# A change to a kernel

A Trainium2 kernel in raw Bass. Each change is traced through the code before it is run; then its result is given, and at the end why.

## The inputs

From the reference program:

~~~python
D_MODEL = 1024
BATCH = 1
SEQ = 256
DEPTH = 1
DEC_BATCH = 8
DEC_SEQ = 1
PAST_LEN = 2048
PAGE_SIZE = 128
N_META = 16
CONV_WIDTH = 31
D_CONV = D_MODEL
N_RET_HEADS = 4
RET_DK = D_MODEL // N_RET_HEADS
RET_DV = 2 * RET_DK
D_QK = N_RET_HEADS * RET_DK
D_V = N_RET_HEADS * RET_DV
CHUNK = 128
ROPE_BASE = 10000.0
N_GROUPS = 4
EXPERTS_PER_GROUP = 4
N_EXPERTS = N_GROUPS * EXPERTS_PER_GROUP
TOP_K_INNER = 2
D_EXPERT = D_MODEL // 2
EPS = 1e-6
D_IN = 2 * D_CONV + 2 * D_QK + 2 * D_V + 2 * D_MODEL
kernel_name = 'hybrid_conv_retention_hmoe_step'
_drawn_inputs = setup_inputs
def setup_inputs(seed: int = 0) -> dict:
    key = jax.random.key(seed)
    ks = jax.random.split(key, 32)
    def nrm(k, shape, scale):
        return jax.random.normal(k, shape, jnp.float32) * scale
    L = DEPTH
    return {
        'x_prompt': nrm(ks[0], (BATCH, SEQ, D_MODEL), 1.0),
        'x_sample': nrm(ks[1], (DEC_BATCH, DEC_SEQ, D_MODEL), 1.0),
        'state_ret': nrm(ks[2], (L, DEC_BATCH, N_RET_HEADS, RET_DK, RET_DV), 0.5),
        'state_conv': nrm(ks[3], (L, DEC_BATCH, CONV_WIDTH - 1, D_CONV), 0.5),
        'meta_tokens': nrm(ks[4], (N_META, D_MODEL), 1.0),
        'norm_mix_g': 1.0 + nrm(ks[5], (L, D_MODEL), 0.02),
        'w_in': nrm(ks[6], (L, D_MODEL, D_IN), D_MODEL ** -0.5),
        'b_gates': nrm(ks[7], (L, 2 * D_MODEL), 0.02),
        'conv_w': nrm(ks[8], (L, CONV_WIDTH, D_CONV), CONV_WIDTH ** -0.5),
        'conv_b': nrm(ks[9], (L, D_CONV), 0.02),
        'conv_ln_g': 1.0 + nrm(ks[10], (L, D_CONV), 0.02),
        'conv_ln_b': nrm(ks[11], (L, D_CONV), 0.02),
        'w_conv_out': nrm(ks[12], (L, D_CONV, D_MODEL), D_CONV ** -0.5),
        'ret_gn_g': 1.0 + nrm(ks[13], (L, D_V), 0.02),
        'w_ret_out': nrm(ks[14], (L, D_V, D_MODEL), D_V ** -0.5),
        'w_o': nrm(ks[15], (L, D_MODEL, D_MODEL), D_MODEL ** -0.5),
        'norm_ffn_g': 1.0 + nrm(ks[16], (L, D_MODEL), 0.02),
        'w_coarse': nrm(ks[17], (L, D_MODEL, N_GROUPS), D_MODEL ** -0.5),
        'b_coarse': nrm(ks[18], (L, N_GROUPS), 0.01),
        'w_fine': nrm(ks[19], (L, D_MODEL, N_EXPERTS), D_MODEL ** -0.5),
        'b_fine': nrm(ks[20], (L, N_EXPERTS), 0.01),
        'w_gate_e': nrm(ks[21], (L, N_EXPERTS, D_MODEL, D_EXPERT), D_MODEL ** -0.5),
        'w_up_e': nrm(ks[22], (L, N_EXPERTS, D_MODEL, D_EXPERT), D_MODEL ** -0.5),
        'w_down_e': nrm(ks[23], (L, N_EXPERTS, D_EXPERT, D_MODEL), D_EXPERT ** -0.5),
        'norm_final_g': 1.0 + nrm(ks[24], (D_MODEL,), 0.02),
    }
def setup_inputs(seed=0):
    import zlib
    import numpy as np
    out = dict(_drawn_inputs(seed))
    spreads = {}
    factors = {'b_gates': 8.0,
     'conv_ln_g': 19.187,
     'conv_ln_b': 18.75,
     'ret_gn_g': 21.54,
     'b_coarse': 22.365,
     'b_fine': 31.529,
     'norm_final_g': 7.822,
     'norm_ffn_g': 5.113}
    for name, (base, spread) in spreads.items():
        noise = np.random.default_rng([zlib.crc32(name.encode()), seed]).standard_normal(out[name].shape)
        drawn = base * np.exp(spread * noise) if base else spread * noise
        out[name] = __import__('jax').numpy.asarray(drawn.astype(out[name].dtype))
    for name, factor in factors.items():
        out[name] = (out[name] * factor).astype(out[name].dtype)
    return out
~~~

## The kernel

This version passes the check below. Parts that the changes do not touch are left out, as marked.

~~~python
import concourse.bass as bass
from concourse import mybir
from contextlib import ExitStack
import numpy as np
D = 1024
KT = D // 128
SEQ, NMETA, NSAMP = 256, 16, 8
TP = NMETA + SEQ
T = TP + NSAMP
TOKENS = [(0, 128), (128, 128), (256, T - 256)]
NH, DK, DV = 4, 256, 512
ET = NH * DV // 128
CW = 31
PAD = CW - 1
# ... lines 15 to 26 left out
PAR = {}
_n = 0
for _name, _k in (("norm_mix", 8), ("b_gates", 16), ("conv_b", 8), ("ln_g", 8), ("ln_b", 8), ("gn_g", 16),
                  ("norm_ffn", 8), ("norm_final", 8)):
    PAR[_name] = _n
    _n += _k
# ... lines 33 to 43 stand in the diff
    c = np.ones((128, NMCON), np.float32)
    i = np.arange(128)
    c[:, 0:128] = i[:, None] < i[None, :]
    c[:, 256:384] = i[None, :]
    return c
def constants():
    c = np.zeros((128, NCON), np.float32)
    def put(name, a):
        at, k = CON[name]
        c[:, at:at + k] = a
# ... lines 54 to 63 left out
    for tt, (t0, n) in enumerate(TOKENS):
# ... lines 65 to 71 left out
    put("rank", np.tile(np.arange(4, 0, -1), (128, 1)))
# ... lines 73 to 91 left out
for _w, _u in enumerate(UNITS):
    FIRST.setdefault(_u[0], _w)
GLU, GRET = FIRST["glu_b"], FIRST["gret"]
EXTRA_END = GRET + 16
TILES = []
# ... lines 97 to 107 stand in the diff
        if s == "ret":
            if i % 2:
                add((("m", w), "A"))
        elif s in ("q", "k", "v", "glu_b"):
            add((("m", w), "A"))
        elif s == "gate_b" or s == "glu_a" or s in ("gret", "cout", "wo"):
# ... lines 114 to 123 stand in the diff
            k = w - GLU
            if k < NH:
                add((("score", k), "D"))
                add((("kt", k, 0), "A"))
                add((("kt", k, 1), "A"))
            if 1 <= k <= NH:
# ... lines 130 to 150 left out
    for tt in range(3):
        for hf in range(2):
# ... lines 153 to 181 left out
for _i, (_name, _f) in enumerate(TILES):
# ... lines 183 to 199 left out
SLOT, BEFORE, _last = {}, {}, {}
for _w in range(len(UNITS)):
    SLOT[_w] = _w % WS if _w < NMIX else (_w - NMIX) % ES
# ... lines 203 to 209 stand in the diff
    with ctx:
        def sb(name, shape, dt=f32):
            return ctx.enter_context(nc.sbuf_tensor(name, shape, dt))
# ... lines 213 to 223 stand in the diff
        raw = [sb(f"raw{i}", [128, 2048]) for i in range(WS)]
        w_hi = [sb(f"w_hi{i}", [128, 1024], f32r) for i in range(WS)]
        w_lo = [sb(f"w_lo{i}", [128, 1024], f32r) for i in range(WS)]
        sg = sb("sg", [128, 2, T])
        rstd = sb("rstd", [128, T])
        mixer = [("v_tok", [128, 3, NH * DV], f32), ("k_tok", [128, 2, 3, DK], f32), ("P", [128, 432], f32), ("osb", [128, DV], f32)]
        with ExitStack() as mx:
            def mo(sets):
                out, most = {}, 0
                for s in sets:
                    size = 0
                    with ExitStack() as inner:
                        for n, shape, dt in s:
                            out[n] = inner.enter_context(nc.sbuf_tensor(n, shape, dt))
                            size += -(-int(np.prod(shape[1:])) * 4 // 32) * 32
# ... lines 239 to 253 stand in the diff
            R6 = mo([[("qk", [128, 2, 2, T], f32)], [("gsq", [128, 4, T], f32)]])
            R7 = mo([[("rot", [128, 2, 2, T], f32)], [("tg", [128, 2, T], f32), ("gstd", [128, T], f32)]])
            R8 = mo([[("vT", [128, 2, T], f32)], [("S_out", [128, 2, DV], f32)]])
            vT, S_out = R8["vT"], R8["S_out"]
            qm = mx.enter_context(nc.sbuf_tensor("qm", [128, KT, NSAMP, NSAMP], f32))
# ... lines 259 to 293 left out
            sq1 = me.enter_context(nc.sbuf_tensor("sq1", [128, KT, T], f32))
        with ExitStack() as me:
            y_tok = me.enter_context(nc.sbuf_tensor("y_tok", [128, 3, D], f32))
# ... lines 297 to 309 stand in the diff
        def cst(name):
            at, k = CON[name]
            return con[:, at:at + k]
        ident = cst("ident")
# ... lines 314 to 320 stand in the diff
        Sp_stored = [sem(f"Sp_stored{i}") for i in range(2)]
        rows_stored, y_stored = sem("rows_stored"), sem("y_stored")
        hi_ready, lo_ready, unit_mid = sem("hi_ready"), sem("lo_ready"), sem("unit_mid")
        tile_ready = sem("tile_ready")
        act_freed, dve_freed = sem("act_freed"), sem("dve_freed")
        act_chain, dve_chain = sem("act_chain"), sem("dve_chain")
        S_used, S_scaled = sem("S_used"), sem("S_scaled")
        sig_ready, sq_ready, h_ready, hhi_ready, hlo_ready = (sem(n) for n in ("sig_ready", "sq_ready", "h_ready", "hhi_ready", "hlo_ready"))
        qk_ready, qm_ready, oc_ready, osq_ready, std_ready = (sem(n) for n in ("qk_ready", "qm_ready", "oc_ready", "osq_ready", "std_ready"))
        y_ready, yhi_ready, ylo_ready = sem("y_ready"), sem("yhi_ready"), sem("ylo_ready")
        m_ready, mhi_ready, mlo_ready = sem("m_ready"), sem("mhi_ready"), sem("mlo_ready")
        cc_ready, csq_ready, cz_ready, chi_ready, clo_ready, csig_ready = (sem(n) for n in ("cc_ready", "csq_ready", "cz_ready", "chi_ready", "clo_ready", "csig_ready"))
        conv_step, osb_ready, rot_ready, x2_ready = sem("conv_step"), sem("osb_ready"), sem("rot_ready"), sem("x2_ready")
        ex_ready, d_ready, member_ready, pos_ready, hthi_ready = (sem(n) for n in ("ex_ready", "d_ready", "member_ready", "pos_ready", "hthi_ready"))
        G_ready, Gc_ready, aThi_ready, yhi2_ready, ylo2_ready, sg2_ready, cslot_ready = (sem(n) for n in (
            "G_ready", "Gc_ready", "aThi_ready", "yhi2_ready", "ylo2_ready", "sg2_ready", "cslot_ready"))
        mcon_in, zero_ready = sem("mcon_in"), sem("zero_ready")
        fin_sq, fin_std, fin_h, fin_tile, fin_act, fin_dve = (sem(n) for n in ("fin_sq", "fin_std", "fin_h", "fin_tile", "fin_act", "fin_dve"))
        def bank(name):
            return banks[TILE[name][0] % BANKS]
        def seen(e, name):
            e.wait_ge(tile_ready, TILE[name][0] + 1)
        def evacuated(e, name):
            _, f, k = TILE[name]
            e.wait_ge(act_freed if f == "A" else dve_freed, k)
# ... lines 346 to 359 left out
        def weights_of(c):
# ... lines 361 to 363 left out
            if s in cols:
                at = cols[s] + un[1] * 128
                return A["w_in"][0].rearrange("(k p) n -> p k n", p=128)[:, :, at:at + 256], 8
            if s == "ret":
                at = un[1] // 2 * 128
                return A["w_ret_out"][0].rearrange("(k p) n -> p k n", p=128)[:, :, at:at + 128], 16
            if s in ("cout", "wo"):
                at = un[1] * 128
# ... lines 372 to 375 left out
            at = un[2] // 2 * 512
# ... lines 377 to 395 left out
        def dve_is_done(e):
            e.wait_ge(pos_ready, 1)
        block_1 = nc.Block()
# ... lines 399 to 411 stand in the diff
                src, k = weights_of(c)
                sp.dma_start(raw[c % WS][:, :].rearrange("p (k n) -> p k n", k=k), src).then_inc(raw_in[c % WS], 16)
            for c in range((NMIX + PER_ROUND) // 2):
                load_weights(c)
            dve_is_done(sp)
            def more(r):
                for c in range((NMIX + r * PER_ROUND) // 2, (NMIX + (r + 1) * PER_ROUND) // 2):
                    load_weights(c)
# ... lines 420 to 432 stand in the diff
                src = A["state_ret"][0, b:b + 2, h].rearrange("b (t p) e -> p b t e", p=128)
                for i in range(2):
                    pool.dma_start(S_ring[:, s % 2, i], src[:, i]).then_inc(S_in[s % 2], 16)
            def store(s):
                h, b = s // 4, s % 4 * 2
                dst = O["ret_sample"][0, b:b + 2, h].rearrange("b (t p) e -> p b t e", p=128)
                evacuated(pool, ("vb", s, 1))
                for i in range(2):
# ... lines 441 to 446 stand in the diff
                    for dt in range(2):
                        evacuated(pool, ("S", h, dt))
                        pool.dma_start(O["ret_prompt"][0, 0, h, dt * 128:(dt + 1) * 128, :], S_out[:, dt, :]).then_inc(Sp_stored[dt], 16)
# ... lines 450 to 458 left out
            pool.dma_start(mcon[:, :], C2).then_inc(mcon_in, 16)
            evacuated(pool, ("ut", 1))
            ut = utok[0:PAD + NSAMP, :, :].rearrange("p a b -> p (a b)")
            pool.dma_start(O["conv_prompt"][0, 0], ut[0:PAD, :]).then_inc(rows_stored, 16)
            pool.dma_start(O["conv_sample"][0, :, CW - 2, :], ut[PAD:PAD + NSAMP, :]).then_inc(rows_stored, 16)
        @block.scalar
        def _(act):
            n = {"chain": 0}
            def link(ins):
                n["chain"] += 1
                ins.then_inc(act_chain, 1)
                act.wait_ge(act_chain, n["chain"])
            def hi(w):
# ... lines 472 to 474 left out
                    act.wait_ge(raw_in[(w // 2) % WS], 16 * (w // 2 // WS + 1))
                if w in BEFORE:
                    unit_used(act, BEFORE[w])
# ... lines 478 to 510 stand in the diff
                hi(w + 2)
                if w > GRET and w <= GRET + 16:
                    f = w - 1 - GRET
                    act.wait_ge(y_ready, f + 1)
                    act.activation(on_hi[:, f, :], oT[:, f, :], ACT.Copy).then_inc(yhi_ready, 1)
                if w > FIRST["cout"] and w <= FIRST["cout"] + 8:
                    f = w - 1 - FIRST["cout"]
                    act.wait_ge(m_ready, f + 1)
                    act.activation(m_hi[:, f, :], yb[:, f, :], ACT.Copy).then_inc(mhi_ready, 1)
                if s in ("q", "k"):
# ... lines 521 to 524 left out
                    free(act.activation(qk[:, p % 2, i % 2, :], bank(("m", w))[:, 0:T], ACT.Copy,
                                        scale=1.0 if s == "q" else DK ** -0.5))
# ... lines 527 to 542 left out
                if s == "ret" and i % 2 == 1:
                    seen(act, ("m", w))
                    if i == 1:
                        act.wait_ge(ylo_ready, ET)
                    free(act.activation(yb[:, i // 2, :], bank(("m", w))[:, 0:T], ACT.Copy))
                if s == "gate_b":
# ... lines 549 to 551 left out
                    act.activation(sg[:, i % 2, :], bank(("m", w))[:, 0:T], ACT.Sigmoid,
                                   bias=par[:, PAR["b_gates"] + 8 + i:PAR["b_gates"] + 9 + i]).then_inc(sig_ready, 1)
                if s == "gate_a":
# ... lines 555 to 565 stand in the diff
                        act.wait_ge(qm_ready, 1)
                    if k < NH:
                        for tt in range(3):
                            nt = min(128, TP - TOKENS[tt][0])
# ... lines 570 to 573 left out
                            col = tt * DK if tt < 2 else 0
                            ins = act.activation(k_tok[0:nt, k % 2, tt, :], bank(nm)[0:nt, col:col + DK], ACT.Copy,
                                                 scale=kdecay[0:nt, tt, k:k + 1])
# ... lines 577 to 601 left out
                    if k >= 6 and (k - 6) % 4 == 0 and k <= 18:
# ... lines 603 to 606 left out
                        act.activation(gsq[:, :, :], oT[:, 4 * h:4 * h + 4, :], ACT.Square).then_inc(osq_ready, 1)
# ... lines 608 to 613 left out
                    if k in (20, 21):
                        q = k - 20
                        if q == 0:
                            act.wait_ge(Sp_stored[0], 16 * NH)
                            act.wait_ge(Sp_stored[1], 16 * NH)
                        seen(act, ("ut", q))
                        free(act.activation(utok[0:PAD + NSAMP, q, :], bank(("ut", q))[0:PAD + NSAMP, :], ACT.Copy))
                if GLU - 1 <= w < GRET - 1:
# ... lines 622 to 624 left out
                    act.activation(v, v, ACT.Copy, scale=GAMMA[s2 // 4]).then_inc(S_scaled, 1)
                if w == FIRST["cout"] - 4:
# ... lines 627 to 629 left out
                    act.activation(ln_sq[:, :, :], conv[:, :, :], ACT.Square).then_inc(csq_ready, 1)
# ... lines 631 to 633 left out
                if w == FIRST["cout"] - 2:
                    act.wait_ge(cz_ready, 1)
                    for f in range(KT):
                        g = par[:, PAR["ln_g"] + f:PAR["ln_g"] + f + 1]
                        b = par[:, PAR["ln_b"] + f:PAR["ln_b"] + f + 1]
                        act.activation(ln_sq[:, f, :], conv[:, f, :], ACT.Sigmoid, scale=g, bias=b).then_inc(csig_ready, 1)
                if w == FIRST["cout"] - 1:
                    for f in range(KT):
                        act.wait_ge(cz_ready, 2 + f)
                        act.activation(c_hi[:, f, :], conv[:, f, :], ACT.Copy).then_inc(chi_ready, 1)
            for k in range(2):
                evacuated(act, ("m", FIRST["wo"] + 4 * k + 3))
# ... lines 646 to 652 stand in the diff
            for tt, (t0, nt) in enumerate(TOKENS):
                for hf2 in range(2):
                    seen(act, ("ht", tt, hf2))
                    act.activation(h2t_hi[0:nt, tt, hf2 * 512:(hf2 + 1) * 512], bank(("ht", tt, hf2))[0:nt, :], ACT.Copy).then_inc(hthi_ready, 1)
# ... lines 657 to 660 left out
            def x_tiles(p, js, rd):
                for j in js:
                    seen(act, ("x", p, j, rd))
                    dst = (x_hi if j < 4 else x_lo)[p % 2]
                    src = bank(("x", p, j, rd))[:, :].rearrange("p (k e c) -> p e k c", k=2, e=2)
                    k = 2 * (j % 4)
                    free(act.activation(dst[:, :, k:k + 2, :], src, ACT.Copy))
            def experts_act(rd):
# ... lines 669 to 674 left out
                for e in range(NE + 1):
# ... lines 676 to 685 left out
                    if e > 0:
# ... lines 687 to 689 left out
                        act.activation(aT_hi[:, :, :], bank(("tr", e - 1, rd))[:, :].rearrange("p (k c) -> p k c", k=4),
                                       ACT.Copy).then_inc(aThi_ready, 1)
# ... lines 692 to 704 left out
                    if e > 0:
                        act.wait_ge(cslot_ready, n_e + e)
                        for j in range(2):
# ... lines 708 to 712 left out
                            act.activation(Y_hi[:, (e - 1) % YS, j * 512:(j + 1) * 512], bank(("dn", e - 1, j, rd))[:, :], ACT.Copy,
                                           scale=cslot[:, e - 1:e]).then_inc(yhi2_ready, 1)
# ... lines 715 to 718 left out
        def _(dve):
            n = {"chain": 0, "conv": 0, "u": -1}
            def link(ins):
                n["chain"] += 1
                ins.then_inc(dve_chain, 1)
                dve.wait_ge(dve_chain, n["chain"])
            def free(ins):
                ins.then_inc(dve_freed, 1)
            def lo(w):
# ... lines 728 to 730 left out
                dve.tensor_tensor(part_view(w_lo, w), raw_view(w), part_view(w_hi, w).bitcast(f32), ALU.subtract).then_inc(lo_ready, 1)
# ... lines 732 to 735 left out
            def conv_steps(k):
                for _ in range(k):
# ... lines 738 to 744 left out
                    w_t = cw[:, f, t:t + 1]
                    out, src = conv[:, f, 0:TP], u[:, f, t:t + TP]
                    if t == 0:
                        dve.tensor_scalar(out, src, w_t, par[:, PAR["conv_b"] + f:PAR["conv_b"] + f + 1],
                                          ALU.mult, ALU.add).then_inc(conv_step, 1)
                    else:
# ... lines 751 to 780 stand in the diff
                s, i = UNITS[w]
                lo(w + 2)
                if w > GRET and w <= GRET + 16:
                    f = w - 1 - GRET
                    dve.wait_ge(yhi_ready, f + 1)
                    dve.tensor_tensor(on_lo[:, f, :], oT[:, f, :], on_hi[:, f, :].bitcast(f32), ALU.subtract).then_inc(ylo_ready, 1)
                if w > FIRST["cout"] and w <= FIRST["cout"] + 8:
                    f = w - 1 - FIRST["cout"]
                    dve.wait_ge(mhi_ready, f + 1)
                    dve.tensor_tensor(m_lo[:, f, :], yb[:, f, :], m_hi[:, f, :].bitcast(f32), ALU.subtract).then_inc(mlo_ready, 1)
                if s in ("q", "k") and i % 2 == 1:
                    p = (0 if s == "q" else 4) + i // 2
                    dst = qT if s == "q" else kT
# ... lines 794 to 799 left out
                    dve.tensor_tensor(dst[:, i, :], rot[:, 1, 0, :], rot[:, 0, 1, :], ALU.add).then_inc(rot_ready, 1)
# ... lines 801 to 805 left out
                if s == "gret":
# ... lines 807 to 814 left out
                    dve.scalar_tensor_tensor(out=oT[:, i, :], in0=oT[:, i, :], scalar=g, in1=tg[:, i % 2, :],
                                             op0=ALU.mult, op1=ALU.mult).then_inc(y_ready, 1)
                if s == "gate_b":
                    evacuated(dve, ("m", FIRST["ret"] + 2 * i + 1))
                    dve.wait_ge(sig_ready, 16 + i + 1)
                    free(dve.tensor_tensor(yb[:, i, :], yb[:, i, :], sg[:, i % 2, :], ALU.mult))
                if s == "cout":
                    seen(dve, ("m", w))
                    evacuated(dve, ("m", FIRST["gate_a"] + i))
                    free(dve.tensor_tensor(ga[:, i, :], bank(("m", w))[:, 0:T], ga[:, i, :], ALU.mult))
# ... lines 825 to 840 stand in the diff
                        last = dve.tensor_tensor(v, v, wb, ALU.mult)
                    link(last)
                    sl = slice(4 * (w - 6), 4 * (w - 6) + 4)
                    link(dve.tensor_reduce(out=csamp[:, sl, :], in_=stT[:, sl, :].rearrange("p f (b t) -> p f b t", b=NSAMP),
                                      axis=AX.X, op=ALU.add))
                    for f in range(4 * (w - 6), 4 * (w - 6) + 4):
                        last = dve.tensor_scalar(csamp[:, f, :], csamp[:, f, :], par[:, PAR["conv_b"] + f:PAR["conv_b"] + f + 1],
                                                 None, ALU.add)
# ... lines 849 to 937 left out
            for tt, (t0, nt) in enumerate(TOKENS):
                for hf2 in range(2):
                    dve.wait_ge(hthi_ready, 2 * tt + hf2 + 1)
                    sl = slice(hf2 * 512, (hf2 + 1) * 512)
# ... lines 942 to 949 left out
            rank = cst("rank").rearrange("p (a k) -> p a k", a=1).broadcast_to([128, 3, 4])
# ... lines 951 to 1020 left out
            def experts_dve(rd):
# ... lines 1022 to 1030 left out
                for e in range(NE + 1):
# ... lines 1032 to 1058 left out
                    if e > 0:
                        for j in range(2):
# ... lines 1061 to 1065 left out
                            sl = slice(j * 512, (j + 1) * 512)
# ... lines 1067 to 1079 left out
        def _(pe):
            at = {"i": 0}
            def opened(name):
                i = TILE[name][0]
                assert i == at["i"], (name, TILES[at["i"]])
                at["i"] += 1
                if i >= BANKS:
                    evacuated(pe, TILES[i - BANKS][0])
                return banks[i % BANKS]
            def done(ins):
                ins.then_inc(tile_ready, 1)
            def passes(out, w, ks, x_hi, x_lo, k0=0, m=None, first=True, last=True):
                hi, lo = part_view(w_hi, w), part_view(w_lo, w)
                cols = slice(0, 128) if m is None else slice(m * 128, (m + 1) * 128)
                for k in range(ks):
                    for j, (a, b) in enumerate(((hi, x_hi), (hi, x_lo), (lo, x_hi))):
# ... lines 1096 to 1121 stand in the diff
                if s % 4 == 0 and h >= 1:
                    pe.wait_ge(osb_ready, h)
                for j in range(2):
                    smp = 2 * (s % 4) + j
                    for dt in range(2):
                        q = 32 * (2 * j + dt)
                        ins = pe.matmul(o_samp[q:q + NSAMP, :], qm[:, 2 * h + dt, smp, :], S_ring[:, s % 2, j, dt, :],
                                        start=s % 4 == 0, stop=s % 4 == 3)
                ins.then_inc(S_used, 1)
# ... lines 1131 to 1137 stand in the diff
                        pe.wait_ge(ylo_ready, ET - 1)
                    if i == 1:
                        pe.wait_ge(ylo_ready, ET)
                    if i % 2 == 0:
                        b = opened(("m", w + 1))
# ... lines 1143 to 1145 left out
                else:
                    xh, xl = h_hi, h_lo
                    if s == "cout":
                        xh, xl = c_hi, c_lo
                        if i == 0:
                            pe.wait_ge(clo_ready, KT)
                    if s == "wo":
                        xh, xl = m_hi, m_lo
                        if i == 0:
# ... lines 1155 to 1174 stand in the diff
                    b = opened(("vt", j))
                    for tt, (t0, nt) in enumerate(TOKENS):
                        ins = pe.transpose(b[0:nt, tt * 128:tt * 128 + 128], vT[:, j % 2, t0:t0 + nt], ident)
                    done(ins)
                if GLU <= w < EXTRA_END:
                    k = w - GLU
                    if k < NH:
# ... lines 1182 to 1184 left out
                        col = 0
# ... lines 1186 to 1201 left out
                    if 1 <= k <= NH:
# ... lines 1203 to 1205 left out
                        for et in range(4):
                            b = opened(("o", h, et))
                            col = 0
# ... lines 1209 to 1262 left out
                if w == FIRST["cout"] - 4:
                    pe.wait_ge(conv_step, KT * CW + 1)
# ... lines 1265 to 1267 left out
                    done(ins)
                if w == FIRST["cout"] - 3:
                    pe.wait_ge(csq_ready, 1)
                    b = opened(("lv",))
                    for f in range(KT):
# ... lines 1273 to 1282 stand in the diff
                for hf2 in range(2):
                    b = opened(("ht", tt, hf2))
                    for f in range(4):
                        ins = pe.transpose(b[0:nt, f * 128:(f + 1) * 128], h2f[:, 4 * hf2 + f, t0:t0 + nt], ident)
                    done(ins)
# ... lines 1288 to 1304 left out
            def gather(p, js, rd):
                pe.wait_ge(G_ready, rd * NE // 2 + p + 1)
                for j in js:
                    b = opened(("x", p, j, rd))
                    src = h2t_hi if j < 4 else h2t_lo
# ... lines 1310 to 1379 left out
        with nc.Block() as block_2:
            fin_banks = {("yt", tt, hf2): 1 + 2 * tt + hf2 for tt in range(3) for hf2 in range(2)}
            @block_2.scalar
            def _(act):
# ... lines 1384 to 1387 left out
                for tt, (t0, nt) in enumerate(TOKENS):
                    act.wait_ge(fin_tile, 2 + 2 * tt)
                    act.activation(y_tok[0:nt, tt, 0:512], banks[fin_banks[("yt", tt, 0)]][0:nt, :], ACT.Copy).then_inc(fin_act, 1)
            @block_2.vector
            def _(dve):
                dve.wait_ge(fin_std, 1)
                dve.reciprocal(rstd[:, :], rstd[:, :]).then_inc(fin_std, 1)
                dve.wait_ge(fin_std, 2)
                for f in range(KT):
                    g = par[:, PAR["norm_final"] + f:PAR["norm_final"] + f + 1]
                    dve.scalar_tensor_tensor(out=hfin[:, f, :], in0=xT[:, f, :], scalar=g, in1=rstd[:, :],
                                             op0=ALU.mult, op1=ALU.mult).then_inc(fin_h, 1)
                for tt, (t0, nt) in enumerate(TOKENS):
                    dve.wait_ge(fin_tile, 3 + 2 * tt)
                    dve.tensor_copy(y_tok[0:nt, tt, 512:1024], banks[fin_banks[("yt", tt, 1)]][0:nt, :]).then_inc(fin_dve, 1)
            @block_2.tensor
            def _(pe):
# ... lines 1405 to 1408 left out
                for tt, (t0, nt) in enumerate(TOKENS):
                    for hf2 in range(2):
                        b = banks[fin_banks[("yt", tt, hf2)]]
                        for f in range(4):
                            pe.wait_ge(fin_h, 4 * hf2 + f + 1)
# ... lines 1414 to 1416 left out
            def _(sp):
                n1 = 128 - NMETA
                sp.wait_ge(fin_act, 1)
                sp.wait_ge(fin_dve, 1)
                sp.dma_start(O["y_prompt"][0, 0:n1], y_tok[NMETA:128, 0, :]).then_inc(y_stored, 16)
                sp.wait_ge(fin_act, 2)
                sp.wait_ge(fin_dve, 2)
                sp.dma_start(O["y_prompt"][0, n1:n1 + 128], y_tok[:, 1, :]).then_inc(y_stored, 16)
                sp.wait_ge(fin_act, 3)
                sp.wait_ge(fin_dve, 3)
                sp.dma_start(O["y_prompt"][0, n1 + 128:SEQ], y_tok[0:16, 2, :]).then_inc(y_stored, 16)
                sp.dma_start(O["y_sample"][:, 0, :], y_tok[16:24, 2, :]).then_inc(y_stored, 16)
                sp.wait_ge(y_stored, 16 * 4)
                sp.wait_ge(rows_stored, 16 * 3)
                for i in range(2):
                    sp.wait_ge(S_stored[i], 16 * 16)
# ... lines 1433 to 1441 stand in the diff
    import numpy as _np
    import concourse.bacc as _bacc
    from concourse import mybir as _mybir
    from concourse.bass_utils import run_bass_kernel_spmd as _run
    nc = _bacc.Bacc("TRN2", target_bir_lowering=False, num_devices=1)
    arrays, A, O = {}, {}, {}
    for name in _INS:
# ... lines 1449 to 1454 stand in the diff
    for name, shape in _OUTS:
        O[name] = nc.dram_tensor(f"out_{name}", shape, _mybir.dt.float32, kind="ExternalOutput").ap()
# ... lines 1457 to 1462 stand in the diff
~~~

## The check

Each version is built for the chip and then run in the instruction-level simulator with its race detector on. The run must end, and the outputs must be finite and agree with the reference within bounds. A version can fail by a data race, a semaphore race, a deadlock, NaN or inf, wrong values, a read of memory that it has not written, or a refusal by the build. The simulator fills memory that was never written with NaN and refuses most reads of bytes that still belong to an earlier tile. The race detector takes semaphore waits and drains, with what follows from them, as order. Queue order serves between TensorE's matmuls and transposes, except in the row-tile case below; on another engine it does not order a compute instruction's write after an earlier compute instruction's read, whatever the distance. It also counts as data races, when nothing orders them, two engines on one PSUM bank and 32-partition quadrant, reads included; two matmuls from different row tiles of one tiling mode into one bank and quadrant; and two Pool instructions in which different Q7 cores both read or both write the same 16 partitions, the cores being counted from each operand's start partition. A wait on an engine's compute instruction covers its earlier compute instructions. Most reads of SBUF or PSUM bytes last written under another tensor's name are refused, padding included.

## Change 1, to the kernel above

~~~diff
--- before.py
+++ after.py
@@ -33,11 +33,33 @@
 NPAR = _n
 CON = {}
 _n = 0
-for _name, _k in (("ident", 128), ("cos", T), ("sin", T), ("mask", NH * TP), ("kdecay", 3 * NH), ("mean_d", 128),
-                  ("mean_v", 128), ("eps", 1), ("rank", 4), ("quads", NSAMP)):
+for _name, _k in (("ident", 128), ("eps", 1), ("cos", T), ("sin", T), ("mask", NH * TP), ("kdecay", 3 * NH),
+                  ("mean_d", 128), ("mean_v", 128), ("rank", 4), ("quads", NSAMP)):
     CON[_name] = (_n, _k)
     _n += _k
 NCON = _n
+FIRST_CON = 129
+VEC = {"par": (0, NPAR), "cw": (NPAR, KT * CW), "wr": (NPAR + KT * CW, KT * 20), "br": (NPAR + KT * CW + KT * 20, 1)}
+NVEC = NPAR + KT * CW + KT * 20 + 1
+def laid_out_vectors(inputs):
+    A = {n: np.asarray(a) for n, a in inputs.items()}
+    v = np.zeros((128, NVEC), np.float32)
+    def put(name, a):
+        at, k = VEC[name]
+        v[:a.shape[0], at:at + k] = a
+    rows = [A[n].reshape(-1, 128) for n in ("norm_mix_g", "b_gates", "conv_b", "conv_ln_g", "conv_ln_b", "ret_gn_g",
+                                            "norm_ffn_g", "norm_final_g")]
+    put("par", np.concatenate(rows, 0).T)
+    put("cw", A["conv_w"][0].reshape(CW, KT, 128).transpose(2, 1, 0).reshape(128, KT * CW))
+    router = np.concatenate([A["w_coarse"][0], A["w_fine"][0]], 1)
+    put("wr", router.reshape(KT, 128, 20).transpose(1, 0, 2).reshape(128, KT * 20))
+    put("br", np.concatenate([A["b_coarse"][0], A["b_fine"][0]])[:, None])
+    return v
+def laid_out_tokens(inputs):
+    A = {n: np.asarray(inputs[n]) for n in ("meta_tokens", "x_prompt", "x_sample")}
+    return np.concatenate([A["meta_tokens"], A["x_prompt"][0], A["x_sample"][:, 0]], 0)
+def by_feature(a):
+    return np.ascontiguousarray(a.T.reshape(KT, 128, -1).transpose(1, 0, 2))
 MCON = {"before": 0, "ones": 128, "iota": 256}
 NMCON = 384
 def moe_constants():
@@ -97,11 +119,8 @@
 UNIT_TILE = {}
 def _tiles():
     add = TILES.append
-    for tt in range(3):
-        for hf in range(2):
-            add((("xt", tt, hf), "D" if hf else "A"))
-    add((("par",), "D"))
-    add((("norm", 0), "A"))
+    for f in range(KT):
+        add((("xt", f), "D"))
     for w in range(NMIX):
         u = UNITS[w]
         s, i = u
@@ -114,10 +133,6 @@
             add((("m", w), "D"))
         elif s == "gate_a":
             add((("m", w), "A"))
-        if w == 1:
-            add((("cw",), "D"))
-        if 2 <= w < 6:
-            add((("sc", (w - 2) // 2, w % 2), "A"))
         if FIRST["v"] < w <= FIRST["v"] + 16:
             add((("vt", w - 1 - FIRST["v"]), "D"))
         if GLU <= w < EXTRA_END:
@@ -203,7 +218,7 @@
     if SLOT[_w] in _last:
         BEFORE[_w] = _last[SLOT[_w]]
     _last[SLOT[_w]] = _w
-def build(nc, A, C, C2, O):
+def build(nc, A, L, C, C2, O):
     f32, f32r = mybir.dt.float32, mybir.dt.float32r
     ALU, ACT, AX = mybir.AluOpType, mybir.ActivationFunctionType, mybir.AxisListType
     ctx = ExitStack()
@@ -213,11 +228,10 @@
         def sem(name):
             return ctx.enter_context(nc.semaphore(name))
         con = sb("con", [128, NCON])
-        par_rows = sb("par_rows", [NPAR, 128])
-        par = sb("par", [128, NPAR])
-        cw = sb("cw", [128, KT, CW])
-        wr = sb("wr", [128, KT, 20])
-        br = sb("br", [20, 1])
+        vec = sb("vec", [128, NVEC])
+        ssq = sb("ssq", [128, 3])
+        std = sb("std", [128, 3])
+        warm = sb("warm", [1, 1])
         xT = sb("xT", [128, KT, T])
         h_hi = sb("h_hi", [128, KT, T], f32r)
         h_lo = sb("h_lo", [128, KT, T], f32r)
@@ -239,15 +253,15 @@
                     most = max(most, size)
                 mx.enter_context(nc.sbuf_tensor(f"hold_{s[0][0]}", [128, most // 4], f32))
                 return out
-            R1 = mo([mixer, [("x_tok", [128, 3, D], f32), ("sc_rows", [120, 2, D], f32)],
+            R1 = mo([mixer, [("x_tok", [128, 3, D], f32)],
                      [("on_hi", [128, ET, T], f32r), ("on_lo", [128, ET, T], f32r)],
                      [("m_hi", [128, KT, T], f32r), ("m_lo", [128, KT, T], f32r)]])
-            R2 = mo([[("oT", [128, ET, T], f32)], [("stT", [128, KT, 240], f32), ("cw_rows", [CW, D], f32)],
+            R2 = mo([[("oT", [128, ET, T], f32)], [("stT", [128, KT, 240], f32)],
                      [("yb", [128, KT, T], f32), ("ga", [128, KT, T], f32)]])
             R3 = mo([[("qT", [128, KT, T], f32), ("kT", [128, KT, T], f32)],
-                     [("dummy_q", [128, KT, T], f32), ("sq0", [128, KT, T], f32)],
+                     [("xs_tok", [128, 3, D], f32)],
                      [("c_hi", [128, KT, T], f32r), ("c_lo", [128, KT, T], f32r)]])
-            R4 = mo([[("conv", [128, KT, T], f32)], [("hf", [128, KT, T], f32)]])
+            R4 = mo([[("conv", [128, KT, T], f32)]])
             R5 = mo([[("S_ring", [128, 2, 2, 2, DV], f32)], [("ln_sq", [128, KT, T], f32)]])
             u = mx.enter_context(nc.sbuf_tensor("u", [128, KT, UW], f32))
             csamp = mx.enter_context(nc.sbuf_tensor("csamp", [128, KT, NSAMP], f32))
@@ -297,13 +311,13 @@
             sq2 = me.enter_context(nc.sbuf_tensor("sq2", [128, KT, T], f32))
             hfin = me.enter_context(nc.sbuf_tensor("hfin", [128, KT, T], f32))
         v_tok, k_tok, P, osb = R1["v_tok"], R1["k_tok"], R1["P"], R1["osb"]
-        x_tok, sc_rows = R1["x_tok"], R1["sc_rows"]
+        x_tok, xs_tok = R1["x_tok"], R3["xs_tok"]
         on_hi, on_lo, m_hi, m_lo = R1["on_hi"], R1["on_lo"], R1["m_hi"], R1["m_lo"]
-        oT, stT, cw_rows, yb, ga = R2["oT"], R2["stT"], R2["cw_rows"], R2["yb"], R2["ga"]
-        qT, kT, sq0, c_hi, c_lo = R3["qT"], R3["kT"], R3["sq0"], R3["c_hi"], R3["c_lo"]
+        oT, stT, yb, ga = R2["oT"], R2["stT"], R2["yb"], R2["ga"]
+        qT, kT, c_hi, c_lo = R3["qT"], R3["kT"], R3["c_hi"], R3["c_lo"]
         x_hi = [h_hi[:, :, :].rearrange("p k t -> p (k t)")[:, 0:2 * D].rearrange("p (e k c) -> p e k c", e=2, k=KT), x_hi1[:, :, :, :]]
         x_lo = [h_lo[:, :, :].rearrange("p k t -> p (k t)")[:, 0:2 * D].rearrange("p (e k c) -> p e k c", e=2, k=KT), x_lo1[:, :, :, :]]
-        conv, hf, S_ring, ln_sq = R4["conv"], R4["hf"], R5["S_ring"], R5["ln_sq"]
+        conv, S_ring, ln_sq = R4["conv"], R5["S_ring"], R5["ln_sq"]
         qk, gsq, rot, tg, gstd = R6["qk"], R6["gsq"], R7["rot"], R7["tg"], R7["gstd"]
         banks = [ctx.enter_context(nc.psum_tensor(f"bank{i}", [128, 512], f32)) for i in range(8)]
         o_samp = banks[7]
@@ -314,7 +328,15 @@
         mask = cst("mask").rearrange("p (h i) -> p h i", h=NH)
         kdecay = cst("kdecay").rearrange("p (t h) -> p t h", t=3)
         eps = cst("eps")
-        x_in, con_in, par_in, sc_in, cw_in, wr_in = (sem(n) for n in ("x_in", "con_in", "par_in", "sc_in", "cw_in", "wr_in"))
+        def vect(name):
+            at, k = VEC[name]
+            return vec[:, at:at + k]
+        par, br = vect("par"), vect("br")[0:20, :]
+        cw = vect("cw").rearrange("p (f t) -> p f t", f=KT)
+        wr = vect("wr").rearrange("p (k n) -> p k n", k=KT)
+        x_in = [sem(f"x_in{i}") for i in range(3)]
+        ident_in, con_in, vec_in, sc_in, xT_in = (sem(n) for n in ("ident_in", "con_in", "vec_in", "sc_in", "xT_in"))
+        table_ready, std0_ready, xs_ready = sem("table_ready"), sem("std0_ready"), sem("xs_ready")
         raw_in = [sem(f"raw_in{i}") for i in range(WS)]
         S_in = [sem(f"S_in{i}") for i in range(2)]
         S_stored = [sem(f"S_stored{i}") for i in range(2)]
@@ -399,13 +421,8 @@
         block = block_1.__enter__()
         @block.sync
         def _(sp):
-            xs, meta = A["x_prompt"][0], A["meta_tokens"]
-            n1 = 128 - NMETA
-            sp.dma_start(x_tok[0:NMETA, 0, :], meta).then_inc(x_in, 16)
-            sp.dma_start(x_tok[NMETA:128, 0, :], xs[0:n1]).then_inc(x_in, 16)
-            sp.dma_start(x_tok[:, 1, :], xs[n1:n1 + 128]).then_inc(x_in, 16)
-            sp.dma_start(x_tok[0:16, 2, :], xs[n1 + 128:SEQ]).then_inc(x_in, 16)
-            sp.dma_start(x_tok[16:24, 2, :], A["x_sample"][:, 0, :]).then_inc(x_in, 16)
+            for tt, (t0, nt) in enumerate(TOKENS):
+                sp.dma_start(x_tok[0:nt, tt, :], L["tokens"][t0:t0 + nt]).then_inc(x_in[tt], 16)
             def load_weights(c):
                 if c >= WS:
                     sp.wait_ge(lo_ready, 2 * (c - WS) + 2)
@@ -420,13 +437,9 @@
             later_rounds(sp, more)
         @block.gpsimd
         def _(pool):
-            pool.dma_start(cw_rows[:, :], A["conv_w"][0]).then_inc(cw_in, 16)
-            for r in range(2):
-                pool.dma_start(sc_rows[:, r, :], A["state_conv"][0, 4 * r:4 * r + 4].rearrange("b t d -> (b t) d")).then_inc(sc_in, 16)
-            pool.dma_start(wr[:, :, 0:4], A["w_coarse"][0].rearrange("(k p) n -> p k n", p=128)).then_inc(wr_in, 16)
-            pool.dma_start(wr[:, :, 4:20], A["w_fine"][0].rearrange("(k p) n -> p k n", p=128)).then_inc(wr_in, 16)
-            pool.dma_start(br[0:4, :], A["b_coarse"][0].rearrange("(n a) -> n a", a=1)).then_inc(wr_in, 16)
-            pool.dma_start(br[4:20, :], A["b_fine"][0].rearrange("(n a) -> n a", a=1)).then_inc(wr_in, 16)
+            pool.wait_ge(x_in[2], 16)
+            pool.dma_start(stT[:, :, :], L["state_conv_t"]).then_inc(sc_in, 16)
+            seen(pool, ("m", 0))
             pool.dma_start(O["conv_sample"][0, :, 0:CW - 2, :], A["state_conv"][0, :, 1:CW - 1, :]).then_inc(rows_stored, 16)
             def load(s):
                 h, b = s // 4, s % 4 * 2
@@ -441,6 +454,7 @@
                     pool.dma_start(dst[:, i], S_ring[:, s % 2, i]).then_inc(S_stored[s % 2], 16)
             load(0)
             load(1)
+            pool.dma_start(xT[:, :, :], L["tokens_t"]).then_inc(xT_in, 16)
             for s in range(16):
                 if s >= 1 and s <= NH:
                     h = s - 1
@@ -478,33 +492,23 @@
                 act.activation(part_view(w_hi, w), raw_view(w), ACT.Copy).then_inc(hi_ready, 1)
             def free(ins):
                 ins.then_inc(act_freed, 1)
-            act.dma_start(con[:, :], C).then_inc(con_in, 16)
-            at = 0
-            for name in ("norm_mix_g", "b_gates", "conv_b", "conv_ln_g", "conv_ln_b", "ret_gn_g", "norm_ffn_g"):
-                v = A[name][0].rearrange("(k p) -> k p", p=128)
-                act.dma_start(par_rows[at:at + v.shape[0], :], v).then_inc(par_in, 16)
-                at += v.shape[0]
-            act.dma_start(par_rows[at:at + 8, :], A["norm_final_g"].rearrange("(k p) -> k p", p=128)).then_inc(par_in, 16)
+            act.dma_start(con[:, 0:FIRST_CON], C[:, 0:FIRST_CON]).then_inc(ident_in, 16)
+            act.dma_start(vec[:, :], L["vectors"]).then_inc(vec_in, 16)
+            act.wait_ge(table_ready, 1)
+            act.activation(warm[:, :], std[0:1, 0:1], ACT.Sqrt)
+            act.wait_ge(ident_in, 16)
             for tt, (t0, nt) in enumerate(TOKENS):
-                seen(act, ("xt", tt, 0))
-                src = bank(("xt", tt, 0))[:, :].rearrange("p (f n) -> p f n", f=4)[:, :, 0:nt]
-                free(act.activation(xT[:, 0:4, t0:t0 + nt], src, ACT.Copy))
-            evacuated(act, ("xt", 2, 0))
-            act.activation(sq0[:, 0:4, :], xT[:, 0:4, :], ACT.Square).then_inc(sq_ready, 1)
-            evacuated(act, ("xt", 2, 1))
-            act.activation(sq0[:, 4:8, :], xT[:, 4:8, :], ACT.Square).then_inc(sq_ready, 1)
-            def norm_act(i, hsrc):
-                seen(act, ("norm", i))
-                if i == 0:
-                    act.wait_ge(con_in, 16)
-                ins = act.activation(rstd[:, :], bank(("norm", i))[:, 0:T], ACT.Sqrt, bias=eps)
-                free(ins)
-                if i < 2:
-                    for k in range(2):
-                        act.wait_ge(h_ready, 2 * i + k + 1)
-                        act.activation(h_hi[:, 4 * k:4 * k + 4, :], hsrc[:, 4 * k:4 * k + 4, :], ACT.Copy).then_inc(hhi_ready, 1)
+                act.wait_ge(x_in[tt], 16)
+                link(act.activation(xs_tok[0:nt, tt, :], x_tok[0:nt, tt, :], ACT.Square, accum_out=ssq[0:nt, tt:tt + 1]))
+                act.activation(std[0:nt, tt:tt + 1], ssq[0:nt, tt:tt + 1], ACT.Sqrt, scale=1.0 / D,
+                               bias=eps[0:nt, :]).then_inc(std0_ready, 1)
+            act.dma_start(con[:, FIRST_CON:NCON], C[:, FIRST_CON:NCON]).then_inc(con_in, 16)
             hi(0)
-            norm_act(0, hf)
+            act.wait_ge(vec_in, 16)
+            for f in range(KT):
+                seen(act, ("xt", f))
+                act.activation(h_hi[:, f, :], bank(("xt", f))[:, 0:T], ACT.Copy,
+                               scale=par[:, PAR["norm_mix"] + f:PAR["norm_mix"] + f + 1]).then_inc(hhi_ready, 1)
             hi(1)
             for w in range(NMIX):
                 s, i = UNITS[w]
@@ -555,11 +559,8 @@
                     seen(act, ("m", w))
                     free(act.activation(ga[:, i, :], bank(("m", w))[:, 0:T], ACT.Sigmoid,
                                         bias=par[:, PAR["b_gates"] + i:PAR["b_gates"] + 1 + i]))
-                if 2 <= w < 6:
-                    r, hf2 = (w - 2) // 2, w % 2
-                    seen(act, ("sc", r, hf2))
-                    free(act.activation(stT[:, 4 * hf2:4 * hf2 + 4, r * 120:(r + 1) * 120],
-                                        bank(("sc", r, hf2))[:, 0:480].rearrange("p (f n) -> p f n", f=4), ACT.Copy))
+                if w == 0:
+                    act.wait_ge(con_in, 16)
                 if GLU <= w < EXTRA_END:
                     k = w - GLU
                     if k == 0:
@@ -646,7 +647,6 @@
                 act.activation(sq1[:, 4 * k:4 * k + 4, :], xT[:, 4 * k:4 * k + 4, :], ACT.Square).then_inc(sq_ready, 1)
             seen(act, ("norm", 1))
             free(act.activation(rstd[:, :], bank(("norm", 1))[:, 0:T], ACT.Sqrt, bias=eps))
-            act.wait_ge(wr_in, 64)
             seen(act, ("logit",))
             free(act.activation(lgT[:, :], bank(("logit",))[0:20, 0:T], ACT.Identity, bias=br[:, 0:1]))
             act.wait_ge(zero_ready, 2)
@@ -751,30 +751,21 @@
                         dve.wait_ge(conv_step, c - 1)
                         dve.scalar_tensor_tensor(out=out, in0=src, scalar=w_t, in1=out, op0=ALU.mult,
                                                  op1=ALU.add).then_inc(conv_step, 1)
+            dve.memset(std[:, :], 1.0).then_inc(table_ready, 1)
             dve.memset(u[:, :, 0:PAD], 0.0)
             for tt, (t0, nt) in enumerate(TOKENS):
-                seen(dve, ("xt", tt, 1))
-                src = bank(("xt", tt, 1))[:, :].rearrange("p (f n) -> p f n", f=4)[:, :, 0:nt]
-                free(dve.tensor_copy(xT[:, 4:8, t0:t0 + nt], src))
-            seen(dve, ("par",))
-            free(dve.tensor_copy(par[:, :], bank(("par",))[:, 0:NPAR]))
-            def norm_dve(i, name, dst):
-                evacuated(dve, ("norm", i))
-                link(dve.reciprocal(rstd[:, :], rstd[:, :]))
-                for f in range(KT):
-                    g = par[:, PAR[name] + f:PAR[name] + f + 1]
-                    ins = dve.scalar_tensor_tensor(out=dst[:, f, :], in0=xT[:, f, :], scalar=g, in1=rstd[:, :],
-                                                   op0=ALU.mult, op1=ALU.mult)
-                    if f % 4 == 3:
-                        ins.then_inc(h_ready, 1)
-                for k in range(2):
-                    dve.wait_ge(hhi_ready, 2 * i + k + 1)
-                    sl = slice(4 * k, 4 * k + 4)
-                    dve.tensor_tensor(h_lo[:, sl, :], dst[:, sl, :], h_hi[:, sl, :].bitcast(f32), ALU.subtract).then_inc(hlo_ready, 1)
+                dve.wait_ge(std0_ready, tt + 1)
+                link(dve.reciprocal(std[0:nt, tt:tt + 1], std[0:nt, tt:tt + 1]))
+                dve.tensor_scalar(xs_tok[0:nt, tt, :], x_tok[0:nt, tt, :], std[0:nt, tt:tt + 1], None, ALU.mult).then_inc(xs_ready, 1)
             lo(0)
-            evacuated(dve, ("par",))
-            norm_dve(0, "norm_mix", hf)
+            dve.wait_ge(vec_in, 16)
+            for f in range(KT):
+                dve.wait_ge(hhi_ready, f + 1)
+                free(dve.scalar_tensor_tensor(out=h_lo[:, f, :], in0=bank(("xt", f))[:, 0:T],
+                                              scalar=par[:, PAR["norm_mix"] + f:PAR["norm_mix"] + f + 1],
+                                              in1=h_hi[:, f, :].bitcast(f32), op0=ALU.mult, op1=ALU.subtract))
             lo(1)
+            dve.wait_ge(con_in, 16)
             cos2 = cst("cos").rearrange("p (a t) -> p a t", a=1).broadcast_to([128, 2, T])
             sin2 = cst("sin").rearrange("p (a t) -> p a t", a=1).broadcast_to([128, 2, T])
             for w in range(NMIX):
@@ -825,16 +816,14 @@
                     evacuated(dve, ("m", w))
                     dve.tensor_tensor(yb[:, i, :], yb[:, i, :], ga[:, i, :], ALU.add).then_inc(m_ready, 1)
                 if s == "wo":
+                    if i == 0:
+                        dve.wait_ge(xT_in, 16)
                     seen(dve, ("m", w))
                     ins = dve.tensor_tensor(xT[:, i, :], bank(("m", w))[:, 0:T], xT[:, i, :], ALU.add)
                     free(ins)
-                if w == 1:
-                    seen(dve, ("cw",))
-                    free(dve.tensor_copy(cw[:, :, :], bank(("cw",))[:, 0:KT * CW].rearrange("p (f t) -> p f t", f=KT)))
                 if w in (6, 7):
                     if w == 6:
-                        evacuated(dve, ("sc", 1, 1))
-                        evacuated(dve, ("cw",))
+                        dve.wait_ge(sc_in, 16)
                     for f in range(4 * (w - 6), 4 * (w - 6) + 4):
                         wb = cw[:, f:f + 1, 0:CW - 1].broadcast_to([128, NSAMP, CW - 1])
                         v = stT[:, f, :].rearrange("p (b t) -> p b t", b=NSAMP)
@@ -1096,26 +1085,20 @@
                         ins = pe.matmul(out, a[:, k, cols], b[:, k0 + k, :], start=first and k == 0 and j == 0,
                                         stop=last and k == ks - 1 and j == 2)
                 return ins
-            pe.wait_ge(con_in, 16)
-            pe.wait_ge(x_in, 80)
-            for tt, (t0, nt) in enumerate(TOKENS):
-                for hf2 in range(2):
-                    b = opened(("xt", tt, hf2))
-                    for f in range(4):
-                        col = (4 * hf2 + f) * 128
-                        ins = pe.transpose(b[:, f * 128:f * 128 + nt], x_tok[0:nt, tt, col:col + 128], ident[0:nt, 0:nt])
-                    done(ins)
-            pe.wait_ge(par_in, 128)
-            b = opened(("par",))
-            done(pe.transpose(b[:, 0:NPAR], par_rows[:, :], ident[0:NPAR, 0:NPAR]))
+            pe.wait_ge(ident_in, 16)
+            for f in range(KT):
+                b = opened(("xt", f))
+                for tt, (t0, nt) in enumerate(TOKENS):
+                    pe.wait_ge(xs_ready, tt + 1)
+                    ins = pe.transpose(b[:, t0:t0 + nt], xs_tok[0:nt, tt, f * 128:(f + 1) * 128], ident[0:nt, 0:nt])
+                done(ins)
             def norm_pe(i, sq):
                 b = opened(("norm", i))
                 for f in range(KT):
                     if f % 4 == 0:
-                        pe.wait_ge(sq_ready, 2 * i + f // 4 + 1)
+                        pe.wait_ge(sq_ready, f // 4 + 1)
                     ins = pe.matmul(b[:, 0:T], cst("mean_d"), sq[:, f, :], start=f == 0, stop=f == KT - 1)
                 done(ins)
-            norm_pe(0, sq0)
             def samp_o(s):
                 h = s // 4
                 evacuated(pe, ("vb", s, 1))
@@ -1131,7 +1114,8 @@
             for w in range(NMIX):
                 s, i = UNITS[w]
                 if w == 0:
-                    pe.wait_ge(hlo_ready, 2)
+                    evacuated(pe, ("xt", KT - 1))
+                    pe.wait_ge(con_in, 16)
                 pe.wait_ge(lo_ready, w + 1)
                 if s == "ret":
                     if i == 0:
@@ -1155,20 +1139,6 @@
                             pe.wait_ge(mlo_ready, KT)
                     b = opened(("m", w))
                     done(passes(b[:, 0:T], w, 8, xh, xl))
-                if w == 1:
-                    pe.wait_ge(cw_in, 16)
-                    b = opened(("cw",))
-                    for f in range(KT):
-                        ins = pe.transpose(b[:, f * CW:(f + 1) * CW], cw_rows[:, f * 128:(f + 1) * 128], ident[0:CW, 0:CW])
-                    done(ins)
-                if 2 <= w < 6:
-                    r, hf2 = (w - 2) // 2, w % 2
-                    pe.wait_ge(sc_in, 32)
-                    b = opened(("sc", r, hf2))
-                    for f in range(4):
-                        col = (4 * hf2 + f) * 128
-                        ins = pe.transpose(b[:, f * 120:(f + 1) * 120], sc_rows[:, r, col:col + 128], ident[0:120, 0:120])
-                    done(ins)
                 if FIRST["v"] < w <= FIRST["v"] + 16:
                     j = w - 1 - FIRST["v"]
                     evacuated(pe, ("m", w - 1))
@@ -1273,10 +1243,10 @@
                         ins = pe.matmul(b[:, 0:T], cst("mean_d"), ln_sq[:, f, :], start=f == 0, stop=f == KT - 1)
                     done(ins)
             norm_pe(1, sq1)
-            pe.wait_ge(wr_in, 64)
+            pe.wait_ge(vec_in, 16)
             b = opened(("logit",))
             for f in range(KT):
-                pe.wait_ge(h_ready, 2 + f + 1)
+                pe.wait_ge(h_ready, f + 1)
                 ins = pe.matmul(b[0:20, 0:T], wr[:, f, :], h2f[:, f, :], start=f == 0, stop=f == KT - 1)
             done(ins)
             for tt, (t0, nt) in enumerate(TOKENS):
@@ -1433,9 +1403,7 @@
                     sp.wait_ge(Sp_stored[i], 16 * NH)
 def hg_before(e, rd):
     return ("hg", (e - 2) % NE, rd if e >= 2 else rd - 1)
-_INS = ["x_prompt", "x_sample", "state_ret", "state_conv", "meta_tokens", "norm_mix_g", "w_in", "b_gates", "conv_w",
-        "conv_b", "conv_ln_g", "conv_ln_b", "w_conv_out", "ret_gn_g", "w_ret_out", "w_o", "norm_ffn_g", "w_coarse",
-        "b_coarse", "w_fine", "b_fine", "w_gate_e", "w_up_e", "w_down_e", "norm_final_g"]
+_INS = ["state_ret", "state_conv", "w_in", "w_conv_out", "w_ret_out", "w_o", "w_gate_e", "w_up_e", "w_down_e"]
 _OUTS = [("y_prompt", (1, SEQ, D)), ("y_sample", (NSAMP, 1, D)), ("ret_prompt", (1, 1, NH, DK, DV)),
          ("conv_prompt", (1, 1, PAD, D)), ("ret_sample", (1, NSAMP, NH, DK, DV)), ("conv_sample", (1, NSAMP, PAD, D))]
 def kernel(**inputs):
@@ -1449,6 +1417,13 @@
         a = _np.ascontiguousarray(inputs[name])
         arrays[f"in_{name}"] = a
         A[name] = nc.dram_tensor(f"in_{name}", a.shape, _mybir.dt.from_np(a.dtype), kind="ExternalInput").ap()
+    tokens = laid_out_tokens(inputs)
+    state = _np.asarray(inputs["state_conv"])[0].reshape(NSAMP * PAD, D)
+    L = {}
+    for name, a in (("tokens", tokens), ("tokens_t", by_feature(tokens)), ("state_conv_t", by_feature(state)),
+                    ("vectors", laid_out_vectors(inputs))):
+        arrays[name] = a
+        L[name] = nc.dram_tensor(name, a.shape, _mybir.dt.from_np(a.dtype), kind="ExternalInput").ap()
     c = constants()
     arrays["constants"] = c
     C = nc.dram_tensor("constants", c.shape, _mybir.dt.from_np(c.dtype), kind="ExternalInput").ap()
@@ -1457,6 +1432,6 @@
     c2 = moe_constants()
     arrays["moe_constants"] = c2
     C2 = nc.dram_tensor("moe_constants", c2.shape, _mybir.dt.from_np(c2.dtype), kind="ExternalInput").ap()
-    build(nc, A, C, C2, O)
+    build(nc, A, L, C, C2, O)
     r = _run(nc, [arrays], core_ids=[0])
     return tuple(r.results[0][f"out_{name}"] for name, _ in _OUTS)
~~~

### Trace

1. The hunks, in order.
- CON: "eps" moves to column 128. FIRST_CON=129. VEC and the host layouts `laid_out_vectors`, `laid_out_tokens` and `by_feature` are new.
- `_tiles`: six "xt", "par", "norm 0", "cw" and four "sc" go. Eight ("xt", f), all "D", come.
- `build`: takes L. par_rows, par, cw, wr, br are replaced by vec; ssq, std, warm are added.
- Regions: sc_rows, cw_rows, dummy_q, sq0, hf go.
- Semaphores: x_in becomes three. ident_in, vec_in, xT_in, table_ready, std0_ready, xs_ready are new. par_in, cw_in, wr_in go.
- SP loads x_tok per token block. Pool loads stT and xT. ACT loads con in two parts and vec, and does the squares, Sqrt and h_hi.
- DVE: xs_tok, h_lo, new waits. PE: eight xt tiles, no norm 0, shifted counts.
- Host: shorter `_INS`, four new DRAM inputs.

2. Columns. ident is 0..127 and eps is 128, so `con[:, 0:FIRST_CON]` carries both. `cst` looks up by name, so the reordering is harmless. NPAR = 8+16+8+8+8+16+8+8 = 80, and the concatenated rows come in PAR's order. cw takes 248 columns laid out p, f, t; wr takes 160 as p, k, n; br is column 488 on 20 partitions. NVEC=489. The views match `cw[:, f, t:t+1]` and `wr[:, f, :]`.

3. Tokens: 16+256+8 = 280 = T. `by_feature` gives [128, 8, 280] for xT. The state, reshaped to 240 rows with b major, gives [128, 8, 240], which is what `rearrange("p (b t) -> p b t", b=NSAMP)` reads.

4. Can the warm activation race? DVE memsets std and increments table_ready. ACT waits for 1, then reads std[0,0] into warm. Later ACT writes std[0:128, 0], a write after a read on its own engine, which queue order alone does not cover. Between them stands `link(act.activation(xs_tok...))`, whose wait on act_chain is on a later ACT instruction and so covers warm. The same link makes ssq ready for the Sqrt.

5. Blocks tt=0, 1, 2, with nt=128, 128, 24. ACT waits x_in[tt] 16, squares x_tok into xs_tok with the sum in ssq, then writes std column tt and raises std0_ready to tt+1. Its bias `eps[0:nt, :]` is loaded, since ident_in is waited for. DVE waits std0_ready tt+1, inverts that column, links, and overwrites xs_tok with x times 1/std. Are the two writers of xs_tok ordered? The std0_ready wait covers ACT's earlier Square. Each x_in semaphore has a single DMA, so no partial count of another can satisfy it.

6. PE for f=0: waits xs_ready 1, 2, 3 and transposes into columns 0..127, 128..255, 256..279 of one bank; 280 columns are within 512. The 24-row transpose follows 128-row ones in the same bank: could that be a row-tile conflict? The check counts different row tiles of one tiling mode; the 24-row operand starts at partition 0 and no second tile of its mode writes there. Each transpose writes separate columns and nothing accumulates, so the bit clearing the Trainium skill's PSUM page describes loses no data.

7. Readers of the banks. ACT waits `seen(act, ("xt", f))`, writes h_hi scaled by the norm_mix column and raises hhi_ready to f+1. DVE waits hhi_ready f+1 before reading the bank, so the two engines do not meet there. DVE's operands are one PSUM tensor, one SBUF tensor and a pointer scalar, which the Trainium skill allows: at most one tensor input from PSUM. The result g·x/std − h_hi is the right remainder.

8. Does bank recycling deadlock? The eight tiles are indices 0..7, dve_freed 1..8. If BANKS is below 8 (its line is left out), a late xt tile waits for an early one's free. That free needs hhi_ready 1, lo(0) and hi(0), which need weights that SP loads, and vec_in. None of these needs a later xt tile, so it moves.

9. Counts by engine. Frees removed on ACT: three xt, norm 0, four sc; on DVE: three xt, par, cw. DVE gains eight, in f order. These match the tile list, and PE's opened order loses the same entries. PE at w=0 waits `evacuated(pe, ("xt", KT - 1))`, dve_freed 8; this covers all h_lo writes and, through hhi_ready 8, all of h_hi. It stands in for hlo_ready 2.

10. sq_ready now comes only from sq1: `f // 4 + 1` gives 1 and 2. h_ready loses norm 0's two increments and PE's logit wait loses its 2. The later h_ready increments are in left-out lines; the former bound 2+f+1 up to 10 implies eight of them.

11. xs_tok takes 12,288 bytes of R3: all of qT (8,960) and part of kT. Can DVE overwrite it while PE transposes? The first qT write follows DVE's wait for hhi_ready 8, which follows `seen` of xt 7, which follows PE's last transpose. x_tok's readers are covered through xs_ready and PE before v_tok is written. Reads of qT and kT follow writes under those names.

12. stT: Pool waits x_in[2], loads; sc_in reaches 16 by one DMA. DVE at w=6 waits for 16 before its in-place multiply. The hazard of oT overwriting stT is against DVE's reads as before; ACT's printed `act.wait_ge(qm_ready, 1)` guards it, and the DVE increment it waits for is in left-out lines. ACT no longer writes stT.

13. xT: Pool's DMA after load(1) fills it. All its earlier readers (sq0, norm_dve) are gone; the first printed reader is wo, with `dve.wait_ge(xT_in, 16)` at i=0. sq1 follows wo's frees. `seen(pool, ("m", 0))` waits for tile 8, which needs nothing from Pool. rows_stored still receives three increments of 16.

14. con's second part: PE and ACT wait con_in at w=0, DVE before cos2. mean_d, mask, kdecay and cos are read after that. The transfer touches columns from 129, apart from PE's ident and ACT's eps. vec is waited for by ACT and DVE before par, cw or br, and by PE before wr. The u memset is followed by links on DVE, so it is complete before the conv.

15. Space: par_rows, par, cw, wr, br were about 2,496 bytes; vec 1,984 and three small tensors about 96. Region maxima do not grow, and the semaphores grow by five. Every `A[...]` printed in `build` after the change is still in `_INS`.

16. No fault was found. The riskiest new access is xs_tok, written by ACT, rewritten by DVE, read by PE and overlaid by qT; it is closed by `dve.wait_ge(std0_ready, tt + 1)`, `pe.wait_ge(xs_ready, tt + 1)` and `dve.wait_ge(hhi_ready, f + 1)`. What remains is in left-out lines. The forecast is a pass.

Verdict before the run: it passes the check (chance of passing: 86 in 100).

### Result

The version passed the check. It also gave the right result on a Trainium2 chip.

## Why change 1 passed

A near version failed with a data race:

~~~text
RaceCondition: Single-core race (core 0)
WRITE(ssq) without proper synchronization with prior op WRITE(ssq) which is Activation instruction #3, but this WRITE is only synchronized with Activation instructions through #0.
Prior Instruction I-904 : ACT Activation wait:S[table_ready]>=1 out=[dt.float32@ssq_set:[[3, 1], [1, 1]]] in=[dt.float32@std_set:[[3, 1], [1, 1]], 0, 1, 0] func=ActivationFunctionType.Sqrt 
Current Instruction I-907 : ACT Activation wait:S[x_in0]>=16 out=[dt.float32@xs_tok_set:[[3072, 128], [1, 1024]], dt.float32@ssq_set:[[3, 128], [1, 1]]] in=[dt.float32@x_tok_set:[[3072, 128], [1, 1024]], 0, 1, 0] func=ActivationFunctionType.Square  update:S[act_chain]++1
~~~

From that version to this one:

~~~diff
--- before.py
+++ after.py
@@ -232,4 +232,5 @@
         ssq = sb("ssq", [128, 3])
         std = sb("std", [128, 3])
+        warm = sb("warm", [1, 1])
         xT = sb("xT", [128, KT, T])
         h_hi = sb("h_hi", [128, KT, T], f32r)
@@ -495,5 +496,5 @@
             act.dma_start(vec[:, :], L["vectors"]).then_inc(vec_in, 16)
             act.wait_ge(table_ready, 1)
-            act.activation(ssq[0:1, 0:1], std[0:1, 0:1], ACT.Sqrt)
+            act.activation(warm[:, :], std[0:1, 0:1], ACT.Sqrt)
             act.wait_ge(ident_in, 16)
             for tt, (t0, nt) in enumerate(TOKENS):
~~~

The easiest place to break was the early `act.activation(warm[:, :], std[0:1, 0:1], ACT.Sqrt)`, added ahead of the token loop. Its output has a tensor of its own, `warm`, that no printed line reads or writes again, so no later write needs ordering against it.

In the near version the same activation wrote `ssq[0:1, 0:1]`. The next compute instruction on that queue, the Square of the first token block with `accum_out=ssq[0:nt, tt:tt + 1]`, writes column 0 of `ssq` on 128 partitions, the first included. Between the two stand only `act.wait_ge(ident_in, 16)` and `act.wait_ge(x_in[tt], 16)`, both on DMAs; neither says that the earlier activation has finished. The message names this pair: I-904, the Sqrt into `ssq`, and I-907, the Square whose second output is `ssq`. The deciding rule, from the message, is that two writes of the same bytes by ACT are not ordered by their place in its queue.

The read of `std[0:1, 0:1]` also needs order against the later Sqrt into `std`. There `link` increments `act_chain` on the Square and waits for it, and the check states that a wait on an engine's compute instruction covers its earlier compute instructions.

The trace in hindsight. The forecast was right. Step 4 decided it: it asked whether the warm activation races and closed the read of `std` with the `act_chain` wait. It did not say that the separate output tensor is what avoids a write-after-write with the Square.

Step 15's sizes hold as padded ones, with each tensor rounded up to 32 bytes a partition: the five old tensors are 512 + 320 + 992 + 640 + 32 = 2,496 bytes (2,468 before padding, since br is 4), and vec is 489 × 4 = 1,956, padded to 1,984.

Step 10 (later `h_ready` increments) and step 12 (the guard before oT overwrites stT) rested on left-out lines, and step 8 left BANKS open; the clean run settles these for the simulator, and the chip gave the right result.

To carry over. When a dummy or warm-up activation is put at the head of an engine's queue, check its output as well as its input: a later write of the same bytes by that engine needs a semaphore wait or an explicit drain between them, or the dummy needs a tensor of its own.
